# A change to a kernel

A Trainium2 kernel in Tile. Each change is traced through the code before it is run; then its result is given, and at the end why.

## The inputs

From the reference program:

~~~python
D_MODEL = 1024
BATCH = 1
SEQ = 512
DEPTH = 1
SSD_EXPAND = 2
SSD_D_INNER = SSD_EXPAND * D_MODEL
SSD_HEAD_DIM = 64
SSD_N_HEADS = SSD_D_INNER // SSD_HEAD_DIM
SSD_N_GROUPS = 4
SSD_D_STATE = 128
SSD_CONV = 4
SSD_CHUNK = 128
SSD_CONV_DIM = SSD_D_INNER + 2 * SSD_N_GROUPS * SSD_D_STATE
ATT_HEAD_DIM = 64
ATT_N_HEADS = D_MODEL // ATT_HEAD_DIM
ATT_N_KV = 4
ATT_WINDOW = 128
ATT_BLOCK = 128
ATT_SCALE = ATT_HEAD_DIM ** -0.5
ROPE_THETA = 500000.0
ROPE_DIM = ATT_HEAD_DIM // 4
MOE_N_GROUPS = 8
MOE_EXPERTS_PER_GROUP = 8
MOE_N_EXPERTS = MOE_N_GROUPS * MOE_EXPERTS_PER_GROUP
MOE_TOP_K = 2
MOE_D_FF = 256
MOE_BLOCK = 128
RMS_EPS = 1e-6
COL_Z = SSD_D_INNER
COL_XBC = SSD_CONV_DIM
COL_DT = SSD_N_HEADS
COL_Q = ATT_N_HEADS * ATT_HEAD_DIM
COL_K = ATT_N_KV * ATT_HEAD_DIM
COL_V = ATT_N_KV * ATT_HEAD_DIM
COL_GATE = D_MODEL
IN_COLS = COL_Z + COL_XBC + COL_DT + COL_Q + COL_K + COL_V + 2 * COL_GATE
DEPTH_2 = 2
N_META = 16
BLOCK_Q = 128
SB_HEADS = 16
EPS = 1e-6
def setup_inputs(seed=0):
    out = dict(first_inputs(seed))
    for name, value in second_inputs(seed + 1).items():
        if name != "x":
            out[name + "_2"] = value
    return out
def setup_inputs(seed=0):
    import zlib
    import numpy as np
    out = dict(_drawn_inputs(seed))
    spreads = {}
    factors = {'ssd_norm_g': 2.845,
     'q_norm_g': 8.0,
     'k_norm_g': 7.701,
     'sinks': 64.0,
     'b_router_group': 4.063,
     'b_router_expert': 4.328,
     'kv_norm_g_2': 2.823,
     'kv_k_norm_g_2': 6.59,
     'b_norm_g_2': 5.737,
     'b_q_norm_g_2': 5.703,
     'b_subln_g_2': 3.027}
    for name, (base, spread) in spreads.items():
        noise = np.random.default_rng([zlib.crc32(name.encode()), seed]).standard_normal(out[name].shape)
        drawn = base * np.exp(spread * noise) if base else spread * noise
        out[name] = __import__('jax').numpy.asarray(drawn.astype(out[name].dtype))
    for name, factor in factors.items():
        out[name] = (out[name] * factor).astype(out[name].dtype)
    return out
~~~

## The kernel

This version passes the check below. Parts that the changes do not touch are left out, as marked.

~~~python
import math
from contextlib import ExitStack
import numpy as np
import concourse.bass as bass
import concourse.tile as tile
from concourse import mybir
F32 = mybir.dt.float32
F32R = mybir.dt.float32r
BF16 = mybir.dt.bfloat16
I32 = mybir.dt.int32
AF = mybir.ActivationFunctionType
ALU = mybir.AluOpType
# ... lines 13 to 49 left out
class K:
# ... lines 51 to 56 left out
    def setup(self):
        tc, ctx, nc = self.tc, self.ctx, self.nc
        self.cp = ctx.enter_context(tc.tile_pool(name="cst", bufs=1))
        self.st = ctx.enter_context(tc.tile_pool(name="st", bufs=1))
        self.gp = ctx.enter_context(tc.tile_pool(name="gp", bufs=1))
        self.ps = ctx.enter_context(tc.tile_pool(name="ps", bufs=1, space=PSUM))
        self.dr = ctx.enter_context(tc.tile_pool(name="dr", bufs=1, space=DRAM))
# ... lines 64 to 71 left out
        self.xs = ExitStack()
        self.xp = self.xs.enter_context(tc.tile_pool(name="xp", bufs=1, side="right"))
# ... lines 74 to 79 left out
    def S(self, dt=F32, name="s"):
        return self.act.tile([128, self.slot], dt, tag="s", bufs=self.NS, name=name)
    def P(self, tag="m", bufs=6, name="pm"):
        return self.ps.tile([128, 512], F32, tag=tag, bufs=bufs, name=name)
    def pin(self, ins):
        return self.tc.keep_in_program_order(ins)
    @property
    def PV(self):
        k = self
        class Pinned:
            def __getattr__(self, name):
                f = getattr(k.nc.vector, name)
                return lambda *a, **kw: k.pin(f(*a, **kw))
# ... lines 93 to 98 left out
        return self.P(tag="d", bufs=2, name="pd")
    def load(self, src, w):
        nc = self.nc
        raw = self.st.tile([128, 2112], F32, tag="raw", bufs=self.NRAW, name="raw")
        nc.sync.dma_start(raw[:, :w], src)
        return raw
    def load_split(self, src, w, K=8, raw=None, g=None):
        nc = self.nc
        raw = self.load(src, w) if raw is None else raw
        if g is not None:
            for x in (slice(0, K // 2), slice(K // 2, K)):
                r3 = raw[:, :w].rearrange("p (k c) -> p k c", k=K)[:, x]
                nc.gpsimd.tensor_tensor(r3, r3, g[:, x].unsqueeze(2).to_broadcast([128, K // 2, w // K]), op=ALU.mult)
        h = self.st.tile([128, 2112], F32R, tag="wh", bufs=self.NSPL, name="wh")
        l = self.st.tile([128, 2112], F32R, tag="wl", bufs=self.NSPL, name="wl")
        for x in (slice(0, w // 2), slice(w // 2, w)):
            nc.scalar.activation(h[:, x], raw[:, x], AF.Copy)
            nc.vector.tensor_tensor(l[:, x], raw[:, x], h[:, x].bitcast(F32), op=ALU.subtract)
        return h[:, :w].rearrange("p (k c) -> p k c", k=K), l[:, :w].rearrange("p (k c) -> p k c", k=K)
    def split(self, src, w=T1, scale=None, eng="v"):
        nc = self.nc
        h, l = self.S(F32R, name="xh"), self.S(F32R, name="xl")
        self.split_to(h[:, :w], l[:, :w], src, scale)
        return h, l
    def split_to(self, h, l, src, scale=None):
        nc = self.nc
        if scale is None:
            nc.scalar.activation(h, src, AF.Copy)
            nc.vector.tensor_tensor(l, src, h.bitcast(F32), op=ALU.subtract)
        else:
# ... lines 129 to 141 stand in the diff
            self.nc.vector.tensor_copy(out, in_)
        else:
            self.nc.scalar.activation(out, in_, AF.Copy)
    def rsqrt(self, out, ss, scale, n, name="rs", rows=128):
        nc = self.nc
        v = self.sm.tile([128, 80], F32, tag="rsv", bufs=2, name=name + "v")[0:rows, :n]
        y = self.sm.tile([128, 80], F32, tag="rsy", bufs=2, name=name + "y")[0:rows, :n]
        t = self.sm.tile([128, 80], F32, tag="rst", bufs=2, name=name + "t")[0:rows, :n]
# ... lines 150 to 163 left out
    def weave(self, main, fills, per_step):
        due = 0.0
        for w in main:
            due = min(due, 4.0) + (per_step if per_step is not None else w)
            while due > 0 and fills:
                c = next(fills[0], None)
                if c is None:
                    fills.pop(0)
                else:
                    due -= c
    def rest(self, fills):
        for f in fills:
            for _ in f:
                pass
# ... lines 178 to 181 left out
    def block1_body(self):
# ... lines 183 to 186 left out
        for t in range(4):
            xt.append([self.S(name="xa")[:, :512] for _ in range(2)])
# ... lines 189 to 228 left out
        self.rest([self.dense_x(conv, 0, 4, raw0)])
        cs = self.sincos(posi)
        dq = [[self.S(name="dq") for _ in range(3)] for _ in range(4)]
        dtr = sm.tile([128, 4, 32], F32, name="dtr")
        for u in range(6):
            w = 264 if u < 4 else 256
            src = I["w_dq264"][u] if u < 4 else I["w_dq256"][u - 4]
            wh, wl = self.load_split(src, 8 * w)
            for t in range(4):
                p = self.PD()
                ts = slice(t * 128, (t + 1) * 128)
                self.mm3(p[:, :w], lambda k: hh[k][:, ts], lambda k: hl[k][:, ts], lambda k: wh[:, k], lambda k: wl[:, k])
# ... lines 241 to 246 left out
        fills = [self.dense_x(conv, 4, 12), self.dense_z(0, 4)]
        self.weave(self.swa(dq, qkg, snk, cs), fills, None)
        self.rest(fills)
        acc = [[None] * 2 for _ in range(4)]
        ya = [[None] * 2 for _ in range(4)]
        del hh, hl
        fills = [self.dense_z(4, 8), self.dense_g()]
        self.wide = 1
        self.weave(self.ssd(dskT, sgT, acc, ya, fills), fills, None)
        self.wide = 2
        self.rest(fills)
        x2 = [[self.S(name="x2") for _ in range(2)] for _ in range(4)]
        th = [[self.S(name="th")[:, :512] for _ in range(2)] for _ in range(4)]
# ... lines 260 to 276 left out
        step = 0
        for _ in self.ssd_out(3, self.last_norm, acc):
            n, t = step // 4, step % 4
# ... lines 280 to 282 left out
            step += 1
            if step == 6:
# ... lines 285 to 287 left out
        for n in range(4):
            wh, wl = self.load_split(I["w_out"][n], 2048)
# ... lines 290 to 292 left out
            for t in range(4):
                ts = slice(t * 128, (t + 1) * 128)
                p = self.PD()
                self.mm3(p[:, :256], lambda k: mh[k][:, ts], lambda k: ml[k][:, ts], lambda k: wh[:, k], lambda k: wl[:, k])
                d = x2[t][n // 2][:, (n % 2) * 256:(n % 2 + 1) * 256]
                nc.vector.tensor_tensor(d, p[:, :256], d, op=ALU.add)
                if n == 3:
                    if t == 2:
                        lg = [self.logits(q, x2[2 * q:2 * q + 2], N) for q in range(2)]
                        next(lg[0])
                    n2 = self.norm2(t, x2[t], N)
                    next(n2)
                    if t == 3:
                        next(lg[1])
                    self.rest([n2])
        self.h2_split(N, 0, 4)
        next(lg[0])
        next(lg[1])
        self.rest(lg)
        self.W0 = self.expert_w(0)
        self.wide = 0
    def norm2_prep(self):
# ... lines 315 to 317 left out
        N = dict(g2=[self.S(name="g2")[:, :512] for _ in range(2)], h2={})
# ... lines 319 to 321 left out
        wr = [self.S(name="wr")[:, :288] for _ in range(2)]
# ... lines 323 to 326 left out
        for i, w in enumerate(N["wr"]):
# ... lines 328 to 335 left out
    def norm2(self, t, x2, N):
# ... lines 337 to 346 left out
        N["h2"][t] = [self.S(name="h2")[:, :512] for _ in range(2)]
# ... lines 348 to 350 left out
    def h2_split(self, N, t0, t1):
        nc = self.nc
        for t in range(t0, t1):
            for h in N["h2"][t]:
                hi, lo = self.X("h2h"), self.X("h2l")
                self.h2[0].append(hi)
                self.h2[1].append(lo)
                x = nc.scalar.activation(hi, h, AF.Copy)
                if t == 3:
                    self.pin(x)
                (nc.vector if t == 3 else nc.gpsimd).tensor_tensor(lo, h, hi.bitcast(F32), op=ALU.subtract)
# ... lines 362 to 397 left out
    def router(self):
        nc, pool, rt, CAP = self.nc, self.mt, self.rt, self.CAP
        lg = self.lg
        V = nc.vector
        T = lambda shape, name, dt=F32: rt.tile(shape, dt, name=name)
        K = lambda shape, name, dt=F32: pool.tile(shape, dt, name=name)
# ... lines 404 to 412 left out
        V.tensor_reduce(el, el4, axis=AX.X, op=ALU.add)
        v1, oh1, f1 = self.first_max(el, 8, "a")
        el2 = T([128, 4, 8], "el2")
        V.scalar_tensor_tensor(el2, oh1, NEG, el, op0=ALU.mult, op1=ALU.add)
        v2, oh2, f2 = self.first_max(el2, 8, "b")
        oh = T([128, 4, 8], "oh12")
        V.tensor_tensor(oh, oh1, oh2, op=ALU.add)
# ... lines 420 to 440 left out
        jk = lambda: self.mp.tile([128, 512], F32, tag="lo", bufs=2, name="jk").rearrange("p (k t e) -> p k t e", k=2, t=4)
# ... lines 442 to 453 left out
        V.tensor_scalar(slot, rank, float(CAP), 8192.0, op0=ALU.is_ge, op1=ALU.mult)
        V.tensor_tensor(eid, eid, rank, op=ALU.add)
        V.tensor_tensor(slot, slot, eid, op=ALU.add)
# ... lines 457 to 460 left out
        V = self.PV
# ... lines 462 to 465 left out
        V.tensor_tensor(sta, cum, cnt, op=ALU.subtract)
# ... lines 467 to 473 left out
        V.tensor_reduce(pg, e, axis=AX.X, op=ALU.add)
        V.reciprocal(pg, pg)
        V.tensor_scalar(s, e2, 1.0, None, op0=ALU.add)
        V.reciprocal(s, s)
        gw = self.gw = [K([128, 4], "gw0"), K([128, 4], "gw1")]
        V.tensor_tensor(gw[0], s, pg, op=ALU.mult)
        V.tensor_tensor(gw[1], gw[0], e2, op=ALU.mult)
        ab = []
        for k in range(2):
            for t in range(4):
                A, B = [rt.tile([128, n], F32, tag="A" + x, bufs=8, name="A" + x) for x, n in (("a", CAP), ("b", 64))]
# ... lines 485 to 498 left out
        V.tensor_tensor(pos, pos, rank, op=ALU.add)
    def moe(self):
        nc, tc, I, CAP = self.nc, self.tc, self.I, self.CAP
        V = nc.vector
        pool = tc.tile_pool
        with pool(name="mt", bufs=1) as self.mt, pool(name="mr", bufs=1) as self.mr, pool(name="mp", bufs=1) as self.mp, ExitStack() as ys:
# ... lines 505 to 528 left out
            W = self.W0
            old = None
            xg = self.xgs[0]
            for e in range(64):
                g, i = divmod(e, GE)
                A = (xg[:, :, i], W)
# ... lines 535 to 541 left out
                if e < 63:
                    W = self.expert_w(e + 1)
# ... lines 544 to 569 left out
                old = sg
# ... lines 571 to 589 left out
        V = self.PV
# ... lines 591 to 595 left out
        V = nc.vector
# ... lines 597 to 608 left out
    def combine_begin(self, hT):
        nc, I = self.nc, self.I
        V = nc.vector
        with self.tc.tile_pool(name="x2p", bufs=1, side="right") as xp:
            prow = self.mp.tile([128, 4, 256], F32R, tag="perm", bufs=2, name="prow").rearrange("p a b -> p (a b)").bitcast(F32)
            for k in range(2):
                pr = self.P()
                for t in range(4):
                    A = xp.tile([128, 128], F32, tag="dg", bufs=2, name="dg")
# ... lines 618 to 649 left out
    def combine(self, hT, PT):
        nc = self.nc
        V = nc.vector
        with self.tc.tile_pool(name="cb", bufs=1, side="right") as cb:
# ... lines 654 to 674 left out
    def overflow(self):
        nc, tc, I, CAP = self.nc, self.tc, self.I, self.CAP
        NB, NM = 1024 // CAP + 1, 511 // CAP + 1
        V = nc.vector
        pa, tab, ph, pq, py, po = [self.P() for _ in range(6)]
# ... lines 680 to 682 left out
        xt = self.mp.tile([128, 512], F32, tag="lo", bufs=2, name="oxt")[:, :8 * CAP]
        idx = self.c[:, C_IOTA:C_IOTA + 64]
        with tc.If(self.full > CAP):
            with tc.tile_pool(name="ov", bufs=1) as ov:
# ... lines 687 to 713 left out
                for k in range(2):
# ... lines 715 to 725 left out
                    for t in range(4):
                        A = ov.tile([128, CAP], F32, tag="oA", bufs=2, name="oA")
# ... lines 728 to 736 left out
                with tc.For_i(0, n, 1) as i:
# ... lines 738 to 745 left out
                    for k, (bp, pp) in enumerate(places):
                        V.tensor_scalar(inb[k], bp, ci, None, op0=ALU.is_equal)
                        for t in range(4):
                            A = perm[t] if k == 0 else ov.tile([128, CAP], F32, tag="oA", bufs=2, name="oA")
# ... lines 750 to 780 left out
        for _ in range(n):
# ... lines 782 to 796 left out
    def expert_w(self, e):
        nc = self.nc
        first = e == 0
        W = []
# ... lines 801 to 816 left out
    def expert_l(self, e, p):
        nc, mp, CAP = self.nc, self.mp, self.CAP
        V = nc.vector
        lo = mp.tile([128, 512], F32, tag="lo", bufs=2, name="lo")[0:CAP]
# ... lines 821 to 826 left out
    def expert_t(self, sg, last=False):
# ... lines 828 to 842 left out
        py = self.P()
# ... lines 844 to 958 left out
        self.oT = {}
# ... lines 960 to 973 left out
    def swa_scores(self, dq, qT, kT, kv, n, mask, snk):
        nc, sm = self.nc, self.sm
        k0 = 0 if n else 128
        nk = 256 - k0
        ks = slice((n - 1) * 128 + k0, (n + 1) * 128)
        qs = slice(n * 128, (n + 1) * 128)
        pp = []
        for par in range(2):
            p = self.P()
            pp.append(p)
            for i in range(2):
                h = 4 * kv + 2 * i + par
                lo = 64 * par
# ... lines 987 to 1028 left out
    def swa_values(self, dq, kv, n, w):
        nc = self.nc
        qs = slice(n * 128, (n + 1) * 128)
# ... lines 1032 to 1044 left out
    def dense_x(self, conv, u0, u1, raws=()):
# ... lines 1046 to 1055 left out
        for u in range(u0, u1):
            wh, wl = self.load_split(self.I["w_xbc"][u], 2048, raw=raws.pop(0) if raws else None)
# ... lines 1058 to 1067 left out
    def dense_z(self, u0, u1):
        nc = self.nc
        z_d = self.z_d
        for u in range(u0, u1):
            wh, wl = self.load_split(self.I["w_z"][u], 2048)
            for i in range(2):
                p = self.PD()
                cs = slice(i * 128, (i + 1) * 128)
# ... lines 1076 to 1081 left out
    def dense_g(self):
        nc = self.nc
        gate_d = self.gate_d
        for which in range(2):
            for n in range(4):
                wh, wl = self.load_split(self.I["w_gate_in"][4 * which + n], 2048)
# ... lines 1088 to 1096 left out
    def attn_out(self, ya):
# ... lines 1098 to 1110 left out
        for n in range(4):
            wh, wl = self.load_split(self.I["w_attn_out"][n], 2048)
            for t in range(4):
# ... lines 1114 to 1120 left out
                cs = slice((n % 2) * 256, (n % 2 + 1) * 256)
                nc.vector.scalar_tensor_tensor(ya[t][n // 2][:, cs], th[t][:, cs], 1.0, p[:, :256], op0=ALU.add, op1=ALU.mult)
                yield 1
    def ssd_out(self, g, st, acc):
        nc = self.nc
        yh, yl, rg = st["yh"], st["yl"], st["rg"]
        for n in range(2):
            wh, wl = self.load_split(self.I["w_ssd_out"][2 * g + n], 2048)
            wh = wh.rearrange("p (k a) c -> p k (a c)", a=2)
            wl = wl.rearrange("p (k a) c -> p k (a c)", a=2)
# ... lines 1131 to 1157 left out
    def conv_tile(self, wh, wl, i, cw):
        nc = self.nc
        p = self.PD()
        cs = slice(i * 128, (i + 1) * 128)
        self.mm3(p, lambda k: wh[:, k, cs], lambda k: wl[:, k, cs], lambda k: self.hh[k][:, :512], lambda k: self.hl[k][:, :512])
        x = self.S(name="cx")
        nc.gpsimd.memset(x[:, 0:3], 0.0)
        nc.scalar.activation(x[:, 3:515], p, AF.Copy)
# ... lines 1166 to 1174 left out
    def ssd(self, dskT, sgT, acc, ya, fills):
        todo = norm = None
        G, bc = self.ssd_load(0), self.ssd_bc(0, 0)
        for g in range(4):
            for c in range(4):
                A = self.ssd_a(g, c, G)
# ... lines 1181 to 1183 left out
                if c == 3:
                    G["z"] = [self.S(name="z")[:, :512] for _ in range(4)]
# ... lines 1186 to 1193 left out
                if c == 1 and g:
                    self.ssd_rms(norm)
                    fills.append(self.ssd_out(g - 1, norm, acc))
                if g == 3 and c == 2:
                    fills.append(self.attn_out(ya))
                if todo is not None:
                    yield from self.ssd_b(*todo)
                    if todo[1] == 3:
                        norm = self.ssd_norm(todo[0], todo[2], sgT)
                todo = (g, c, G, A, dskT)
                if c == 3 and g < 3:
                    G = Gn
        yield from self.ssd_b(*todo)
        self.last_norm = self.ssd_norm(3, todo[2], sgT)
    def ssd_load(self, g):
        nc = self.nc
        BT, CT, Bk = self.S(name="BT"), self.S(name="CT"), self.S(name="Bk")
        xs = [self.S(name="xs") for _ in range(4)]
        nc.sync.dma_start(BT[:, :512], self.xbc_d[16 + g])
        nc.sync.dma_start(CT[:, :512], self.xbc_d[20 + g])
        for i in range(4):
            nc.sync.dma_start(xs[i][:, :512], self.xbc_d[4 * g + i])
        nc.sync.dma_start(Bk[:, :512], self.bk_d[g])
        return dict(BT=BT, CT=CT, Bk=Bk, xs=xs, prev=None)
# ... lines 1218 to 1224 left out
    def ssd_a(self, g, c, G):
# ... lines 1226 to 1230 left out
        A = {}
        p = self.P()
        for i in range(4):
            nc.tensor.transpose(p[:, i * 128:(i + 1) * 128], G["xs"][i][:, ct], self.ident)
# ... lines 1235 to 1262 left out
    def ssd_b(self, g, c, G, A, dskT):
# ... lines 1264 to 1268 left out
        py = self.P()
# ... lines 1270 to 1278 left out
        if c < 3:
            pst = self.P()
            nc.tensor.matmul(pst, lhsT=G["Bk"][:, ct], rhs=A["xde"], start=True, stop=True)
            new = self.S(name="prev")[:, :512]
            if prev is None:
                nc.scalar.activation(new, pst, AF.Copy)
            else:
                nc.gpsimd.tensor_tensor(v8(new), v8(prev), self.cdec[:, c, js].unsqueeze(2).to_broadcast([128, 8, 64]), op=ALU.mult)
                nc.vector.tensor_tensor(new, new, pst, op=ALU.add)
            G["prev"] = new
        for i in range(4):
            x = G["xs"][i][:, ct]
            nc.vector.scalar_tensor_tensor(x, x, dskT[:, 4 * g + i:4 * g + i + 1],
                                           py[:, i * 128:(i + 1) * 128], op0=ALU.mult, op1=ALU.add)
    def ssd_norm(self, g, G, sgT):
# ... lines 1294 to 1296 left out
        for i in range(4):
            y = G["xs"][i][:, :512]
# ... lines 1299 to 1302 left out
            if sq is None:
# ... lines 1304 to 1311 left out
    def ssd_rms(self, st):
        nc, sm = self.nc, self.sm
        sq = st.pop("sq")
# ... lines 1315 to 1320 left out
        st["rg"] = rg
# ... lines 1322 to 1327 left out
    H = ((0, 256), (256, 528))
    HX = ((16, 272), (272, 528))
    def block2_body(self, hT):
# ... lines 1331 to 1333 left out
        ge = cp.tile([128, 128], F32R, name="ge")
        lt = cp.tile([128, 128], F32R, name="ltr")
        nc.scalar.activation(ge, self.c[:, C_GE:C_GE + 128], AF.Copy)
        nc.scalar.activation(lt, self.c[:, C_LT:C_LT + 128], AF.Copy)
        self.ge, self.lt = ge, lt
        self.tc.keep_in_program_order(nc.scalar.preload_act_table_set("natural_log_exp_and_others"))
        with self.tc.tile_pool(name="la", bufs=1) as self.la:
# ... lines 1341 to 1343 left out
        with self.tc.tile_pool(name="wtp", bufs=1) as self.wtp:
            hT, N = self.layer_b(N, gcol["b_norm_g"], gcol["kv_norm_g"], gcol["mlp_g1"])
        self.mlp(hT, N, 1)
    def norm_begin(self, g, d=None, cols=(0, T2)):
        return {"g": g, "d": d, "xs": ([], []), "acc": [None, None], "cols": slice(*cols)}
    def norm_tile(self, N, k, h):
        nc = self.nc
        c = N["cols"]
        if N["d"] is not None:
# ... lines 1353 to 1357 left out
        if N["acc"][x] is None:
# ... lines 1359 to 1362 left out
    def norm_split(self, N, k, h):
        c = N["cols"]
        xh, xl = self.S(F32R, name="hh"), self.S(F32R, name="hl")
        g = N["g"]
        self.split_to(xh[:, c], xl[:, c], h[:, c], None if g is None else g[:, k:k + 1])
        N["xs"][0].append(xh)
        N["xs"][1].append(xl)
    def norm_end(self, N, tiles, row=True):
        nc, sm = self.nc, self.sm
        V = nc.vector
# ... lines 1373 to 1376 left out
        if row:
            v, y, t = self.S(name="rmv"), self.S(name="rb"), self.S(name="rmt")
            for a, b in self.H:
# ... lines 1380 to 1392 left out
        for i, (a, b) in enumerate(tiles):
            nc.tensor.matmul(pc[0:b - a, i:i + 1], lhsT=acc[:, a:b], rhs=self.ones[:, 0:1], start=True, stop=True)
        full = [i for i, (a, b) in enumerate(tiles) if b - a == 128]
        V.tensor_copy(ss[:, full[0]:full[-1] + 1], pc[:, full[0]:full[-1] + 1])
        for i, (a, b) in enumerate(tiles):
            if i not in full:
                V.tensor_copy(ss[0:b - a, i:i + 1], pc[0:b - a, i:i + 1])
        self.rsqrt(rc, ss, 1.0 / D, n)
        return y, rc
    def proj_T(self, W, xs, i, spans, done):
        wh, wl = W
        xh, xl = xs
# ... lines 1405 to 1413 stand in the diff
        a, b = tile_
        p = self.PD()
        self.mm3(p[0:b - a, :256], lambda k: xh[k][:, a:b], lambda k: xl[k][:, a:b], lambda k: wh[:, k], lambda k: wl[:, k])
        done(p[0:b - a, :256])
    KB = [(0, 128), (128, 256), (256, 384), (384, 512), (512, 528)]
    def layer_a(self, hT, g, g1):
        V = self.nc.vector
        h_d = self.H_d("h_d")
        N = self.norm_begin(g, h_d)
        for k in range(8):
            self.norm_tile(N, k, hT[k])
        xs = N["xs"]
        self.o_d = self.dr.tile([8, 128, 528], F32, name="o_d")
        r = {}
        def late():
            r["k"], r["c"] = self.norm_end(N, self.KB)
            r["q"] = self.S(name="rq")
            V.tensor_scalar(r["q"], r["k"], 0.125, None, op0=ALU.mult)
# ... lines 1432 to 1455 stand in the diff
        self.wide = 2
        N = self.norm_begin(g1)
        self.rest([self.out_proj(self.I["a_w_o"], 6, 8, [x[0] for x in o], [x[1] for x in o], ho["h"], self.H, 0, hT, N)])
        self.wide = 0
        return hT, N
    def load_o(self, k):
        o = self.S(name="oTr")
# ... lines 1463 to 1468 stand in the diff
        yield from self.out_proj(self.I["a_w_o"], 0, 6, [x[0] for x in o], [x[1] for x in o], ho["h"], self.H, 0)
    def H_d(self, name):
        return self.dr.tile([8, 128, 528], F32, name=name)
    def H8(self, name="hT"):
        return self.hp.tile([128, T2], F32, tag="h", bufs=8, name=name)
    def unspill(self, d, k, h):
        self.nc.sync.dma_start(h, d[k])
        return h
    def out_proj(self, src, k0, k1, xh, xl, hT, spans, off, out=None, N=None):
        V = self.nc.vector
        for u in range(4):
            wh, wl = self.load_split(src[u][:, 256 * k0:256 * k1], 256 * (k1 - k0), k1 - k0)
            for i in range(2):
                h = hT[2 * u + i]
                d = (out or hT)[2 * u + i]
# ... lines 1484 to 1494 stand in the diff
            W = self.load_split(self.I["a_w_qkv"][base + hg], 2048)
            out[nm] = []
            for i in range(2):
                t = self.H8(nm + "T")
                out[nm].append(t)
                def done(s, p):
                    if r:
                        V.tensor_tensor(t[:, s[0]:s[1]], p, r[nm][:, s[0]:s[1]], op=ALU.mult)
                    else:
                        self.evac(t[:, s[0]:s[1]], p)
                yield from self.proj_T(W, xs, i, self.H, done)
            if not r:
# ... lines 1507 to 1512 stand in the diff
        for b, tl in enumerate(self.KB):
            n = tl[1] - tl[0]
            def done(p):
                h, l = [out["v"][b][0:n, x] for x in range(2)]
                self.split_to(h, l, p.rearrange("p (h d) -> p h d", h=4), rc[0:n, b:b + 1])
            self.proj_tok(W, xs, tl, done)
            yield 1
    def sb_split(self, S, j):
        nc = self.nc
        a, o = slice(64 * (j % 2), 64 * (j % 2) + 64), slice(64 - 64 * (j % 2), 128 - 64 * (j % 2))
        q, k = S["q"][j // 2], S["k"][j // 2]
        qs, ks = [self.la.tile([128, T2], F32R, tag="qk", bufs=7, name=x) for x in ("qs", "ks")]
        if j % 2 == 0:
            S["kl"] = self.la.tile([128, T2], F32R, tag="qk", bufs=7, name="kl")
        kl = S["kl"]
        nc.scalar.activation(qs[a], q[a], AF.Copy)
        nc.gpsimd.tensor_tensor(qs[o], q[a], qs[a].bitcast(F32), op=ALU.subtract)
        nc.scalar.activation(ks[a], k[a], AF.Copy)
# ... lines 1531 to 1546 stand in the diff
        lo = 64 * (j % 2)
        k0, k1 = self.KB[b]
        nk, n = k1 - k0, T2 - k0
        qs, ks, kl = S["qk", j]
        st = 0 if b < 2 else 256
        z, t = self.S(name="zs"), self.S(name="zt")
        sh, sl = self.S(F32R, name="sph"), self.S(F32R, name="spl")
        pad = k0 - st
        mask = self.c[0:nk, C_SBM:C_SBM + nk]
        spans = [(k0, 256), (256, 528)] if b < 2 else [(k0, 528)]
# ... lines 1557 to 1564 stand in the diff
                x = a + nk
            if x < e:
                V.tensor_copy(z[0:nk, x - st:e - st], p[0:nk, x - w0:e - w0])
        zz, tt = z[0:nk, pad:pad + n], t[0:nk, pad:pad + n]
        V.tensor_scalar(tt, zz, 40.0, None, op0=ALU.min)
        nc.scalar.activation(tt, tt, AF.Exp)
        nc.scalar.activation(tt, tt, AF.Ln, bias=1.0)
        V.tensor_tensor(tt, tt, zz, op=ALU.max)
        if pad:
            nc.gpsimd.memset(sh[0:nk, 0:pad].bitcast(F32), 0.0)
            nc.gpsimd.memset(sl[0:nk, 0:pad].bitcast(F32), 0.0)
        self.split_to(sh[0:nk, pad:pad + n], sl[0:nk, pad:pad + n], tt)
        S["a", j, b] = (z, sh, sl, st, pad, nk, n)
    def sb_b(self, S, head, b):
        nc = self.nc
        V = nc.vector
        hg, j = head
# ... lines 1582 to 1597 stand in the diff
        zh, zl = self.S(F32R, name="zh"), self.S(F32R, name="zl")
        if pad:
            nc.gpsimd.memset(zh[0:nk, 0:pad].bitcast(F32), 0.0)
            nc.gpsimd.memset(zl[0:nk, 0:pad].bitcast(F32), 0.0)
        zc = slice(pad, pad + n)
# ... lines 1603 to 1623 stand in the diff
        last = layer == 1
        tl = [(16 + 128 * i, 144 + 128 * i) for i in range(4)]
        xs = N["xs"]
        spans = self.HX if last else self.H
        off = spans[0][0]
        w = spans[-1][1] - off
        N1 = None if last else self.norm_begin(None, self.H_d("h_d"))
        self.wide = 2
        for c in range(4):
            hid = ([], [])
            for u in range(4):
                W = self.load_split(I["mlp_w_in"][layer, 4 * c + u], 2048)
                for i in range(2):
# ... lines 1637 to 1640 left out
                    def done(s, p):
                        a, b = s[0] - off, s[1] - off
                        nc.scalar.activation(r[:, a:b], p, AF.Relu)
                        V.scalar_tensor_tensor(r[:, a:b], p, 0.0, r[:, a:b], op0=ALU.max, op1=ALU.mult)
                    for _ in self.proj_T(W, xs, i, spans, done):
                        pass
                    self.split_to(h[:, :w], l[:, :w], r[:, :w])
                if c == 0 and u == 1:
                    rb, rc = self.norm_end(N, tl, not last)
                    del N
                    if last:
                        V.tensor_tensor(rc, rc, rc, op=ALU.mult)
                    else:
# ... lines 1654 to 1656 left out
                        acc = [self.S(name="acc") for _ in range(8)]
                if last and c == 0 and u == 2:
                    acc = [[self.S(name="acc")[:, :512] for _ in range(2)] for _ in range(4)]
                    for t, (a, b) in enumerate(tl):
# ... lines 1661 to 1665 left out
            if c == 3:
                del xs
            for u in range(4):
                W = self.load_split(I["mlp_w_out"][layer, 4 * c + u], 2048)
                if last:
                    for t in range(4):
                        d = acc[t][u // 2][:, (u % 2) * 256:(u % 2) * 256 + 256]
                        def done(p):
                            V.scalar_tensor_tensor(d, p, rc[:, t:t + 1], d, op0=ALU.mult, op1=ALU.add)
                        self.proj_tok(W, hid, (128 * t, 128 * t + 128), done)
                        if c == 3 and u % 2:
                            nc.sync.dma_start(self.O[128 * t:128 * t + 128, 512 * (u // 2):512 * (u // 2) + 512], acc[t][u // 2])
                else:
                    for i in range(2):
                        k = 2 * u + i
                        d, h = acc[k], hT[k]
                        def done(s, p):
                            x = slice(*s)
                            if c == 0:
                                self.evac(d[:, x], p)
                            elif c < 3:
                                V.tensor_tensor(d[:, x], p, d[:, x], op=ALU.add)
                            else:
                                V.tensor_tensor(d[:, x], p, r2[:, x], op=ALU.mult)
                        for _ in self.proj_T(W, hid, i, spans, done):
                            pass
# ... lines 1692 to 1700 left out
    def layer_b(self, N, bg, kvg, g1):
        nc, I = self.nc, self.I
        V = nc.vector
        xs, h_d = N["xs"], N["d"]
# ... lines 1705 to 1712 left out
        V.tensor_scalar(qg, qg, 0.125, None, op0=ALU.mult)
        qT = [self.H8("qT")[:, :512] for _ in range(8)]
        kT = [self.S(name="kT") for _ in range(8)]
        vt = [[None] * 2 for _ in range(5)]
        def q_half(half):
            tk = []
            return (self.qk_proj(I["b_w_q"], half, xs, self.XT[1:], tk, bg),
                    self.qk_prep(tk, self.XT[1:], half, r, qg, qT, 1, 16))
        def k_half(half, late=None):
            tk = []
            return (self.qk_proj(I["kv_w"], half, xs, self.XT, tk, kvg, late),
                    self.qk_prep(tk, self.XT, half, r, kg, kT, 0, 0))
        def both(a, b):
            for x in a:
                next(b, None)
# ... lines 1728 to 1730 left out
        self.rest([proj])
        proj, prep2 = q_half(0)
        self.rest([both(proj, prep), both(self.v_tok(0, xs, r, vt, kvg), prep2)])
        proj, prep = k_half(1)
        proj2, prep2 = q_half(1)
        fills = [self.v_tok(1, xs, r, vt, kvg), proj, both(proj2, prep), both(self.v_tok(2, xs, r, vt, kvg), prep2),
                 self.v_tok(3, xs, r, vt, kvg)]
        names = list(fills)
        oh, ol = [], []
        ho = []
        def need(g):
            while g in fills:
                self.rest([fills.pop(0)])
        def out_early():
            for k in range(8):
                ho.append(self.unspill(h_d, k, self.H8() if k < 4 else self.S(name="hS")))
            yield from self.out_proj(I["b_w_o"], 0, 4, oh, ol, ho, ((0, 256), (256, 512)), 16)
        def attn():
            todo, outs = [], []
            def step():
                h, i, w = todo.pop(0)
                self.diff_T(h, i, w)
                if i == 3:
                    need(names[(None, 0, 3, 4)[h // 2]] if h // 2 else None)
                    outs.append(self.diff_out(h, vt, sg, oh, ol))
                    next(outs[-1])
            def norm():
                if outs and next(outs[0], 1):
                    outs.pop(0)
                    if len(oh) == 4:
                        fills.append(out_early())
            for h in range(8):
                if h == 4:
                    need(names[3])
                for i in range(4):
                    todo.append((h, i, self.diff_scores(h, i, qT[h], kT[h], lam)))
                    yield 1.6 if h < 4 else 0.8
                    norm()
                    if len(todo) > 4:
                        step()
            while todo:
                step()
# ... lines 1773 to 1777 left out
        self.weave(attn(), fills, None)
        self.rest(fills)
        hT = [ho[k] if k < 4 else self.H8() for k in range(8)]
        self.wide = 2
        N = self.norm_begin(g1, cols=(16, T2))
        self.rest([self.out_proj(I["b_w_o"], 4, 8, oh[4:], ol[4:], ho, ((0, 256), (256, 512)), 16, hT, N)])
        self.wide = 0
        return hT, N
    def v_tok(self, u, xs, r, vt, g):
        V = self.nc.vector
        rc = r["c"]
        W = self.load_split(self.I["kv_w"][4 + u], 2048, g=g)
        for b, tl in enumerate(self.XT):
# ... lines 1791 to 1793 left out
            def done(p):
                V.tensor_scalar(vt[b][u // 2][0:n, (u % 2) * 256:(u % 2) * 256 + 256], p, rc[0:n, b:b + 1], None, op0=ALU.mult)
            self.proj_tok(W, xs, tl, done)
# ... lines 1797 to 1799 left out
        V = nc.vector
# ... lines 1801 to 1806 left out
        V.tensor_reduce(s, pr, axis=AX.X, op=ALU.add)
# ... lines 1808 to 1810 left out
        V.tensor_scalar(lam, lam, init, None, op0=ALU.add)
# ... lines 1812 to 1814 left out
    def qk_proj(self, wsrc, half, xs, tiles, tk, g, late=None):
        for b in tiles:
            tk.append(self.S(name="tk")[:, :512])
        for u in range(2):
            W = self.load_split(wsrc[2 * half + u], 2048, g=g)
            for b, tl in enumerate(tiles):
                n = tl[1] - tl[0]
                def done(p):
                    self.evac(tk[b][0:n, u * 256:u * 256 + 256], p)
                self.proj_tok(W, xs, tl, done)
                yield 1
            if u == 0 and late is not None:
                late()
    def qk_prep(self, tk, tiles, half, r, gain, outT, rc0, shift):
        nc, sm = self.nc, self.sm
        V = nc.vector
# ... lines 1831 to 1838 left out
        for b, tl in enumerate(tiles):
# ... lines 1840 to 1859 left out
    def diff_scores(self, h, i, qT, kT, lam):
        nc, sm = self.nc, self.sm
        V = nc.vector
# ... lines 1863 to 1871 left out
        for x, (a, b) in enumerate(spans):
            e = max(b, a + 256)
            for m in range(2):
                lo = 64 * m
                p = ps[m, x] = self.P()
                nc.tensor.matmul(p[:, :e - a], lhsT=qT[lo:lo + 64, i * 128:(i + 1) * 128], rhs=kT[lo:lo + 64, a:e], start=True, stop=True)
# ... lines 1878 to 1886 left out
        pr = [self.S(name="pr") for _ in range(2)]
        for m in range(2):
            for x, (a, b) in enumerate(spans):
# ... lines 1890 to 1899 left out
    def diff_T(self, h, i, w):
# ... lines 1901 to 1904 left out
        qs = slice(i * 128, (i + 1) * 128)
# ... lines 1906 to 1914 left out
        V = nc.vector
# ... lines 1916 to 1933 left out
        V.tensor_tensor(t, r, r, op=ALU.mult)
        V.scalar_tensor_tensor(t, sq, -0.5, t, op0=ALU.mult, op1=ALU.mult)
        V.scalar_tensor_tensor(r, t, 1.5, r, op0=ALU.add, op1=ALU.mult)
        V.tensor_tensor(r, o, r, op=ALU.mult)
# ... lines 1938 to 1941 left out
def units(w, width=256):
    K, N = w.shape
# ... lines 1944 to 2019 left out
~~~

## The check

Each version is built for the chip and then run in the instruction-level simulator with its race detector on. The run must end, and the outputs must be finite and agree with the reference within bounds. A version can fail by a data race, a semaphore race, a deadlock, NaN or inf, wrong values, a read of memory that it has not written, or a refusal by the build. The simulator fills memory that was never written with NaN and refuses most reads of bytes that still belong to an earlier tile. Tile gives a tile its slot at its first write; tiles of one tag take their slots in the order in which the code first writes them, while other ready work may be reordered; a deadlock over slots is found when the kernel is built.

## Change 1, to the kernel above

~~~diff
--- before.py
+++ after.py
@@ -129,13 +129,22 @@
             nc.scalar.activation(h, src, AF.Copy, scale=scale)
             nc.vector.scalar_tensor_tensor(l, src, scale, h.bitcast(F32), op0=ALU.mult, op1=ALU.subtract)
     def mm3(self, out, ah, al, bh, bl, K=8, start=True, stop=True):
-        nc = self.nc
+        for _ in self.mm3s(out, ah, al, bh, bl, K, K, start, stop):
+            pass
+    def mm3s(self, out, ah, al, bh, bl, K, step, start=True, stop=True):
         n = 3 * K
         i = 0
         for k in range(K):
             for a, b in ((ah, bh), (ah, bl), (al, bh)):
-                nc.tensor.matmul(out, lhsT=a(k), rhs=b(k), start=start and i == 0, stop=stop and i == n - 1)
+                self.mm(out, lhsT=a(k), rhs=b(k), start=start and i == 0, stop=stop and i == n - 1)
                 i += 1
+            if k % step == step - 1:
+                yield
+    ppe = False
+    def mm(self, *a, **kw):
+        x = self.nc.tensor.matmul(*a, **kw)
+        if self.ppe:
+            self.pin(x)
     def evac(self, out, in_):
         self.evac_n += 1
         if self.evac_n % 2:
@@ -1405,9 +1414,10 @@
         cs = slice(i * 128, (i + 1) * 128)
         for a, b in spans:
             p = self.PD()
-            self.mm3(p[:, :b - a], lambda k: wh[:, k, cs], lambda k: wl[:, k, cs], lambda k: xh[k][:, a:b], lambda k: xl[k][:, a:b])
-            done((a, b), p[:, :b - a])
-            yield 1
+            for x, _ in enumerate(self.mm3s(p[:, :b - a], lambda k: wh[:, k, cs], lambda k: wl[:, k, cs], lambda k: xh[k][:, a:b], lambda k: xl[k][:, a:b], 8, 4)):
+                if x:
+                    done((a, b), p[:, :b - a])
+                yield 0.5
     def proj_tok(self, W, xs, tile_, done):
         wh, wl = W
         xh, xl = xs
@@ -1432,24 +1442,26 @@
         sets = [{} for _ in range(4)]
         self.rest([self.qkv(0, xs, r, sets[0], late)])
         del hT, N
-        todo = None
         ho = {}
-        for hg in range(4):
-            if hg < 3:
-                fills = [self.qkv(hg + 1, xs, r, sets[hg + 1])]
-            else:
+        heads = [(hg, j) for hg in range(4) for j in range(4)]
+        fills = []
+        self.ppe = True
+        self.late_v = None
+        for t in range(17):
+            hg, j = heads[t] if t < 16 else (4, 0)
+            if j == 0:
+                self.rest(fills)
+                if hg < 3:
+                    fills = [self.qkv(hg + 1, xs, r, sets[hg + 1])]
+            if hg == 3 and j == 0:
                 del xs
                 r.clear()
-                fills = []
-            for j in range(4):
-                nxt = (hg, j)
-                if hg == 3 and j == 1:
-                    fills = [self.out_early(h_d, ho)]
-                self.weave(self.sb_pair(sets, todo, nxt), fills, 0.75)
-                todo = nxt
-            if hg < 3:
-                self.rest(fills)
-        self.weave(self.sb_pair(sets, todo, None), fills, 1.0)
+            if hg == 3 and j == 1:
+                fills = [self.out_early(h_d, ho)]
+            self.weave(self.sb_pair(sets, heads[t - 1] if t else None, heads[t] if t < 16 else None, heads[t + 1] if t < 15 else None), fills, 0.6)
+        self.late_v()
+        self.late_v = None
+        self.ppe = False
         self.rest(fills)
         o = [self.load_o(k) for k in (6, 7)]
         hT = [self.H8() for _ in range(8)]
@@ -1463,6 +1475,7 @@
         self.nc.sync.dma_start(o, self.o_d[k])
         return self.split(o, w=528)
     def out_early(self, h_d, ho):
+        yield 1
         o = [self.load_o(k) for k in range(6)]
         yield 1
         ho["h"] = [self.unspill(h_d, k, self.S(name="hS")) for k in range(8)]
@@ -1484,11 +1497,13 @@
                 cs = slice(i * 128, (i + 1) * 128)
                 for a, b in spans:
                     p = self.PD()[:, :b - a]
-                    self.mm3(p, lambda k: wh[:, k, cs], lambda k: wl[:, k, cs], lambda k: xh[k][:, a:b], lambda k: xl[k][:, a:b], K=k1 - k0)
+                    for x, _ in enumerate(self.mm3s(p, lambda k: wh[:, k, cs], lambda k: wl[:, k, cs], lambda k: xh[k][:, a:b], lambda k: xl[k][:, a:b], k1 - k0, (k1 - k0) // 2)):
+                        if not x:
+                            yield 0.0625 * (k1 - k0)
                     V.tensor_tensor(d[:, a + off:b + off], p, h[:, a + off:b + off], op=ALU.add)
                     if b == spans[-1][1] and N is not None:
                         self.norm_tile(N, 2 * u + i, d)
-                    yield 1
+                    yield 0.0625 * (k1 - k0)
     def qkv(self, hg, xs, r, out, late=None):
         V = self.nc.vector
         for nm, base in (("q", 0), ("k", 4)):
@@ -1507,6 +1522,7 @@
                 late()
                 for t in out[nm]:
                     V.tensor_tensor(t, t, r[nm], op=ALU.mult)
+        out["ready"] = True
         W = self.load_split(self.I["a_w_qkv"][8 + hg], 2048)
         out["v"] = [self.S(F32R, name="v")[:, :512].rearrange("p (h x d) -> p x h d", h=4, x=2) for _ in self.KB]
         rc = r["c"]
@@ -1531,16 +1547,24 @@
         nc.scalar.activation(ks[o], k[a], AF.Copy)
         nc.gpsimd.tensor_tensor(kl[a], k[a], ks[a].bitcast(F32), op=ALU.subtract)
         S["qk", j] = qs, ks, kl
-    def sb_pair(self, sets, old, new):
-        if new is not None:
+    def sb_pair(self, sets, old, new, nxt):
+        if new is not None and ("qk", new[1]) not in sets[new[0]]:
             self.sb_split(sets[new[0]], new[1])
         for b in (4, 3, 2, 1, 0):
+            v = None
+            if old is not None:
+                v = self.sb_b(sets[old[0]], old, b)
+                next(v)
             if new is not None:
                 self.sb_a(sets[new[0]], new[1], b)
-                yield 1
-            if old is not None:
-                self.sb_b(sets[old[0]], old, b)
-                yield 1
+            if b == 2 and nxt is not None and "ready" in sets[nxt[0]]:
+                self.sb_split(sets[nxt[0]], nxt[1])
+            yield 1
+            if self.late_v is not None:
+                self.late_v()
+                self.late_v = None
+            if v is not None:
+                self.late_v = next(v)
     def sb_a(self, S, j, b):
         nc = self.nc
         V = nc.vector
@@ -1557,8 +1581,8 @@
         for a, e in spans:
             w0 = a if b == 4 else max(st if a < 256 else 256, min(a, e - 256))
             p = self.P()
-            nc.tensor.matmul(p[0:nk, :e - w0], lhsT=ks[:, k0:k1], rhs=qs[:, w0:e], start=True, stop=False)
-            nc.tensor.matmul(p[0:nk, :e - w0], lhsT=kl[lo:lo + 64, k0:k1], rhs=qs[lo:lo + 64, w0:e], start=False, stop=True)
+            self.mm(p[0:nk, :e - w0], lhsT=ks[:, k0:k1], rhs=qs[:, w0:e], start=True, stop=False)
+            self.mm(p[0:nk, :e - w0], lhsT=kl[lo:lo + 64, k0:k1], rhs=qs[lo:lo + 64, w0:e], start=False, stop=True)
             x = a
             if a == k0:
                 V.tensor_tensor(z[0:nk, a - st:a - st + nk], p[0:nk, a - w0:a - w0 + nk], mask, op=ALU.add)
@@ -1582,16 +1606,15 @@
         z, sh, sl, st, pad, nk, n = S.pop(("a", j, b))
         if b == 4:
             self.R = [self.P(), self.P()]
-            self.o = [self.P(), self.P()]
-        R, o = self.R, self.o
+        R = self.R
         vv = S["v"][b][0:nk, :, j]
         halves = ((0, 0, 256), (1, 256, 528)) if b < 2 else ((1, 256, 528),)
         first = {4: (1,), 1: (0,)}.get(b, ())
         last = b == 0
         for i, a, e in halves:
             for x, m in enumerate((sh, sl)):
-                nc.tensor.matmul(R[i][:, :e - a], lhsT=self.ge[0:nk], rhs=m[0:nk, a - st:e - st],
-                                 start=i in first and x == 0, stop=x == 1, skip_group_check=True)
+                self.mm(R[i][:, :e - a], lhsT=self.ge[0:nk], rhs=m[0:nk, a - st:e - st],
+                        start=i in first and x == 0, stop=x == 1, skip_group_check=True)
         for i, a, e in halves:
             x = max(a, self.KB[b][0])
             V.tensor_tensor(z[0:nk, x - st:e - st], z[0:nk, x - st:e - st], R[i][0:nk, x - a:e - a], op=ALU.subtract)
@@ -1603,21 +1626,28 @@
         nc.scalar.activation(z[0:nk, zc], z[0:nk, zc], AF.Exp)
         nc.scalar.activation(zh[0:nk, zc], z[0:nk, zc], AF.Copy)
         nc.gpsimd.tensor_tensor(zl[0:nk, zc], z[0:nk, zc], zh[0:nk, zc].bitcast(F32), op=ALU.subtract)
+        yield
         if not last:
             for i, a, e in halves:
                 for x, m in enumerate((sh, sl)):
-                    nc.tensor.matmul(R[i][:, :e - a], lhsT=self.lt[0:nk], rhs=m[0:nk, a - st:e - st], start=False, stop=False, skip_group_check=True)
-        for i, a, e in halves:
-            for x in (1, 0) if last else (0, 1):
-                nc.tensor.matmul(o[i][0:64 if x else 128, :e - a], lhsT=vv[:, 0] if x else vv, rhs=(zh, zl)[x][0:nk, a - st:e - st],
-                                 start=i in first and not x, stop=last and not x, skip_group_check=True)
-        if last:
-            oT = self.S(name="oT")
-            for i, (a, e) in enumerate(self.H):
-                nc.scalar.activation(oT[0:64, a:e], o[i][64:128, :e - a], AF.Copy)
-                V.tensor_tensor(oT[0:64, a:e], o[i][0:64, :e - a], oT[0:64, a:e], op=ALU.add)
-            h = 4 * hg + j
-            nc.sync.dma_start(self.o_d[h // 2, 64 * (h % 2):64 * (h % 2) + 64], oT[0:64])
+                    self.mm(R[i][:, :e - a], lhsT=self.lt[0:nk], rhs=m[0:nk, a - st:e - st], start=False, stop=False, skip_group_check=True)
+        def values():
+            if b == 4:
+                self.o = [self.P(), self.P()]
+            o = self.o
+            for i, a, e in halves:
+                for x in (1, 0) if last else (0, 1):
+                    self.mm(o[i][0:64 if x else 128, :e - a], lhsT=vv[:, 0] if x else vv, rhs=(zh, zl)[x][0:nk, a - st:e - st],
+                            start=i in first and not x, stop=last and not x, skip_group_check=True)
+            if last:
+                oT = self.S(name="oT")
+                for i, (a, e) in enumerate(self.H):
+                    nc.scalar.activation(oT[0:64, a:e], o[i][64:128, :e - a], AF.Copy)
+                    V.tensor_tensor(oT[0:64, a:e], o[i][0:64, :e - a], oT[0:64, a:e], op=ALU.add)
+                h = 4 * hg + j
+                nc.sync.dma_start(self.o_d[h // 2, 64 * (h % 2):64 * (h % 2) + 64], oT[0:64])
+                self.o = None
+        yield values
     def mlp(self, hT, N, layer):
         nc, I = self.nc, self.I
         V = nc.vector
~~~

### Trace

1. The diff, hunk by hunk.
- `mm3` becomes a wrapper over the generator `mm3s`. `mm` pins matmuls while `ppe` is set.
- `proj_T` is cut into two halves of K=8, so its `d` bank is held across a yield.
- The head loop of `layer_a` becomes 17 trips, with `late_v`, `ppe` and fills at 0.6.
- `out_early` gets a leading yield.
- `out_proj` is cut at `(k1 - k0) // 2`.
- `qkv` sets `out["ready"]`.
- `sb_pair` runs `sb_b` before `sb_a`, splits the next head at b=2 (tag `qk`, 7 slots) and delays the value matmuls by one step.
- `sb_a` uses `mm`.
- `sb_b` becomes a generator that yields once bare and then yields `values`. `self.o` (tag `m`, 6 banks) is taken inside `values`.

2. `mm3s` counts. With K=8 and step=8 it yields once, at k=7, and `mm3` drains it, giving 24 matmuls with start at i=0 and stop at i=23, as before. In `proj_T` step=4 yields at k=3 (x=0) and k=7 (x=1). `if x: done(...)` therefore runs only after matmul 24. In `out_proj` K is 6, 2 or 4, and the step is 3, 1 or 2. Each gives two yields, with the outer yield only at x=0. After x=1 the `for` resumes `mm3s`, which ends, and then `V.tensor_tensor(d...` reads the finished sum. The bare `yield` is None, but `enumerate` swallows it, so `weave` never takes it for an exhausted fill. The group arithmetic is closed.

3. Can a half-done group be spoiled while suspended? Its bank is one `PD` tile. The score, R and o matmuls go to `P()` tiles of tag `m`. The Trainium skill says a group-opening matmul clears written-bits only over its own bank and quadrants, so starts in other banks do not touch it. The lambdas read `a`, `b` and `cs` from the suspended frame, which has not moved on. `weave` drives only `fills[0]`, and `need` in `layer_b` drains in list order, so no second projection starts in the middle of a group. Closed.

4. `sb_b` protocol. The first `next(v)` runs the R matmuls, the subtraction and Exp, and stops at the bare yield. The second runs the `lt` matmuls (if not last) and returns `values`. Per call, `b`, `halves`, `first`, `last`, `zh`, `zl`, `vv`, `hg` and `j` belong to that frame, so a delayed `values` sees its own block. `a`, `e`, `i`, `x` and `o` are local to `values`. Order on R: `ge` of block b, the vector read, `lt` of block b, then `ge` of block b-1 on the next trip. That is the old order.

5. Trips by hand. At t=0, `old` is None, so five `sb_a` calls run and `late_v` stays None. At t=1, b=4: `sb_b(4)`, `sb_a`, yield, no pending call, `late_v` = values(4). At b=3: `sb_b(3)`, `sb_a`, yield, values(4) takes a new `self.o`, `late_v` = values(3). At b=0: values(1) runs and `late_v` = values(0). At t=2, b=4, values(0) of head 0 evacuates o and sets `self.o = None`; the next values(4) comes only at b=3. The two heads never share o. At t=16, `new` and `nxt` are None; values(0) of head 15 remains and is called by the `self.late_v()` after the loop. Nothing is lost or run twice.

6. Start flags of o. o[1] starts in values(4), through `4: (1,)`. o[0] starts in values(1), through `1: (0,)`, with x=0 covering 128 rows before x=1 adds to rows 0:64. The last block runs (1, 0) and stops on x=0. No unset accumulation is met.

7. Banks of tag `m` under pinned matmul order. At b=1: R[1], R[0], o[1] and two score tiles, five. Then o[0] is first written at b=0, after that step's scores have been consumed: two R, two o and at most two scores, six. At the next head's b=4: new R[1], two old o and a score. Six banks suffice in program order, so pinning the tensor queue to that order creates no cycle here.

8. Tag `qk`, 7 slots, with the early split. While head j=1 still runs its b=1 and b=0 blocks, it needs qs, ks and the shared kl; the split of j=2 adds qs, ks and kl, six in all. From j=0 to j=1 the count is 3 + 2. Earlier heads' last reader was their `sb_a` at b=0. The j odd split writes the other 64 partitions of kl, while even-head readers take `kl[lo:lo + 64]`. Closed.

9. Could the early split read q or k before they are written? `"ready"` is set after both names and both i have been issued. If it is absent, the `("qk", new[1]) not in sets[new[0]]` test splits at the next `sb_pair`, after `self.rest(fills)` when j==0. Set hg+1 exists by then. Tag `h`: four tiles per set over two sets is eight, and the old set's last split precedes `qkv(hg + 2)`. Closed.

10. DRAM order of `o_d`. `out_early` starts at t=13 and loads k=0..5, heads 0 to 11. Head 11's final values run at t=13, b=4, only after the first yield. At that first yield due is 0.6, and `out_early` returns its added `yield 1`, leaving -0.4. Then `late_v()` issues the store to `o_d[5]`. At b=3 due is 0.2, and the loads are issued, after that store. Heads 12 to 15 are loaded after the final `self.late_v()`. Tile orders these accesses on the DRAM tile.

11. `del xs` and `r.clear()` at t=12 follow `self.rest(fills)` of the same trip, so `qkv(3)` has finished. At t=16 `rest` drains `out_early`, which needs only `o_d[0:6]`. Closed.

12. Tag `s`. At `sb_a`, five blocks of z, sh and sl make 15, the current zh and zl 17, the delayed zh and zl 19, and the new z, t, sh and sl 23. The old order reached about 20. The growth is about three slots; `NS` is in left-out lines, so the total cannot be formed. The delayed `vv` holds the old v set only until the next head's first step, while the next `qkv` reaches v only after 8 units of fill at 3 per trip, so three v sets do not overlap.

13. Operands. `mm` passes the same shapes and `skip_group_check`; no engine or memory changes. `keep_in_program_order` already takes instructions of other engines. `ppe` goes back to False before `layer_b`.

14. Weighing. The riskiest new accesses are the load of `o_d[5]`, closed by the added `yield 1`, and the o banks, closed by values(0) preceding the next values(4). The only open quantity is `NS`, where a shortage of three slots could show as a slot deadlock at build. No printed line shows a fault, so a pass is expected.

Verdict before the run: it passes the check (chance of passing: 78 in 100).

### Result

The version passed the check.

## Why change 1 passed

A near version produced NaN or inf:

~~~text
NonfiniteError: o_d_15121 has 33792 nan elements, 50%
~~~

From that version to this one:

~~~diff
--- before.py
+++ after.py
@@ -1476,4 +1476,5 @@
         return self.split(o, w=528)
     def out_early(self, h_d, ho):
+        yield 1
         o = [self.load_o(k) for k in range(6)]
         yield 1
~~~

The easiest place to break is the load of `o_d[5]` in `out_early`, because this change delays the value matmuls of a head and, with them, its store to `o_d`.

`values()` for the last block of head 11 is left in `self.late_v` at the end of trip t=12. It is called in trip t=13 at b=4, only after `sb_pair` has yielded. That yield is where `weave` runs the fill, and trip t=13 is where `fills = [self.out_early(h_d, ho)]` starts. With the leading `yield 1`, due goes from 0.6 to -0.4, `late_v()` then issues the store, and the loads come at b=3 when due is 0.2.

The near version lacks that line. Its first `next` issues all six loads before head 11's store. The tile named in the message is `o_d`, and 33792 = 64 x 528, half of one 128 x 528 slice: one head's share. That head is likely head 11, in the upper half of `o_d[5]`; the message names no index.

The deciding rule comes from the code and the check: in traced order the read stood before its write, and never-written memory is NaN. Semaphores derived from that order cannot supply the missing data.

On a chip. No chip run of this version is shown, and a pass in the simulator leaves that open.

The trace in hindsight. The forecast was right. Step 10 decided it: it derived due as 0.6, -0.4 and 0.2, placed head 11's store between the added yield and the loads, and the near version's NaN confirms that this is the line that matters. Recounting gives 8 units of fill before v, 3 per trip, 23 slots of tag `s` for the attention blocks in flight against about 20 before, six banks and six `qk` slots. The pass settles the one open doubt for the build, whether `NS` in the left-out lines allows three more slots; step 12 rested on that.

To carry over. When a store is deferred past a yield that also drives fill generators, find the first fill step that loads those bytes and count the driver's credit to show that the store is issued first.
